# A change to a kernel

A Trainium2 kernel in Tile for eight cores. Each change is traced through the code before it is run; then its result is given, and at the end why.

## The inputs

From the reference program:

~~~python
D_MODEL = 1024
BATCH = 1
SEQ = 512
DEPTH = 2
GRID_W = 64
CTX_LEN = 256
N_MIXERS = 2
N_A = (DEPTH + 1) // 2
N_B = DEPTH // 2
MLA_HEADS = 8
QK_NOPE = 128
QK_ROPE = 64
V_DIM = 128
QK_DIM = QK_NOPE + QK_ROPE
Q_LORA = 384
KV_LORA = 256
ROPE_THETA = 10000.0
Q_BLOCK = 128
GM_CHUNK = 128
GM_GROUPS = 8
GM_HALF = 2 * D_MODEL
GM_GROUP_DIM = GM_HALF // GM_GROUPS
FFN_HIDDEN = 4 * D_MODEL
N_MOD = 6
EPS = 1e-6
kernel_name = "hybrid_mla_gmlp_prefix_dit"
_drawn_inputs = setup_float32
def setup_float32(seed: int = 0) -> dict:
    key = jax.random.key(0)
    ks = jax.random.split(key, 32)
    D = D_MODEL
    def nrm(k, shape, scale):
        return jax.random.normal(k, shape, jnp.float32) * scale
    def gain(k, shape):
        return 1.0 + 0.05 * jax.random.normal(k, shape, jnp.float32)
    return {
        "x": nrm(ks[0], (BATCH, SEQ, D), 1.0),
        "c": nrm(ks[1], (BATCH, D), 1.0),
        "ctx": nrm(ks[2], (BATCH, CTX_LEN, D), 1.0),
        "c_ctx": nrm(ks[3], (D,), 1.0),
        "ada_w": nrm(ks[4], (DEPTH, D, N_MOD * D), 0.5 * D ** -0.5),
        "ada_b": nrm(ks[5], (DEPTH, N_MOD * D), 0.01),
        "norm_mix_g": gain(ks[6], (DEPTH, D)),
        "norm_ffn_g": gain(ks[7], (DEPTH, D)),
        "mla_wq_a": nrm(ks[8], (N_A, D, Q_LORA), D ** -0.5),
        "mla_q_a_norm": gain(ks[9], (N_A, Q_LORA)),
        "mla_wq_b": nrm(ks[10], (N_A, Q_LORA, MLA_HEADS * QK_DIM), Q_LORA ** -0.5),
        "mla_wkv_a": nrm(ks[11], (N_A, D, KV_LORA + QK_ROPE), D ** -0.5),
        "mla_kv_a_norm": gain(ks[12], (N_A, KV_LORA)),
        "mla_wkv_b": nrm(ks[13], (N_A, KV_LORA, MLA_HEADS * (QK_NOPE + V_DIM)), KV_LORA ** -0.5),
        "mla_q_norm": gain(ks[14], (N_A, QK_DIM)),
        "mla_k_norm": gain(ks[15], (N_A, QK_DIM)),
        "mla_wo": nrm(ks[16], (N_A, MLA_HEADS * V_DIM, D), (MLA_HEADS * V_DIM) ** -0.5),
        "gm_w_in": nrm(ks[17], (N_B, D, 2 * GM_HALF), D ** -0.5),
        "gm_ln_g": gain(ks[18], (N_B, GM_HALF)),
        "gm_ln_b": nrm(ks[19], (N_B, GM_HALF), 0.02),
        "gm_ws": nrm(ks[20], (N_B, GM_GROUPS, GM_CHUNK, GM_CHUNK), GM_CHUNK ** -0.5),
        "gm_bs": gain(ks[21], (N_B, GM_GROUPS, GM_CHUNK)),
        "gm_w_out": nrm(ks[22], (N_B, GM_HALF, D), GM_HALF ** -0.5),
        "ffn_w1": nrm(ks[23], (DEPTH, D, FFN_HIDDEN), D ** -0.5),
        "ffn_w2": nrm(ks[24], (DEPTH, FFN_HIDDEN, D), FFN_HIDDEN ** -0.5),
    }
def setup_float32(seed=0):
    import zlib
    import numpy as np
    out = dict(_drawn_inputs(seed))
    spreads = {}
    factors = {'ctx': 5.172,
     'norm_mix_g': 3.273,
     'mla_q_a_norm': 8.0,
     'mla_kv_a_norm': 8.0,
     'mla_q_norm': 8.0,
     'mla_k_norm': 8.0,
     'gm_ln_g': 5.787,
     'gm_ln_b': 25.782,
     'gm_bs': 5.685,
     'norm_ffn_g': 4.388}
    for name, (base, spread) in spreads.items():
        noise = np.random.default_rng([zlib.crc32(name.encode()), seed]).standard_normal(out[name].shape)
        drawn = base * np.exp(spread * noise) if base else spread * noise
        out[name] = __import__('jax').numpy.asarray(drawn.astype(out[name].dtype))
    for name, factor in factors.items():
        out[name] = (out[name] * factor).astype(out[name].dtype)
    return out
def setup_inputs():
    return {k: jnp.asarray(v).astype(jnp.bfloat16) for k, v in setup_float32(0).items()}
~~~

## The kernel

This version passes the check below. Parts that the changes do not touch are left out, as marked.

~~~python
from contextlib import ExitStack
import numpy as np
import concourse.bass as bass
from concourse import mybir
BF = mybir.dt.bfloat16
F16 = mybir.dt.float16
F32 = mybir.dt.float32
I32 = mybir.dt.int32
AF = mybir.ActivationFunctionType
OP = mybir.AluOpType
AX = mybir.AxisListType
EPS = 1e-6
QSC = 1.0 / 16.0
def input_shard_spec():
    a = ("core_a", "core_b", "hbm")
    return {
        "ctx": (None, a, None),
        "c": (None, a),
        "c_ctx": (a,),
        "ada_w": (None, a, None),
        "ffn_w1": (None, None, a),
        "ffn_w2": (None, a, None),
# ... lines 23 to 30 left out
def _rope_table():
    tok = np.arange(512)
    row, col = (tok // 64).astype(np.float32), (tok % 64).astype(np.float32)
    inv = (np.float32(10000.0) ** (-np.arange(0, 32, 2, dtype=np.float32) / 32)).astype(np.float32)
    ar, ac = row[:, None] * inv[None], col[:, None] * inv[None]
    ang = np.concatenate([ar, ar, ac, ac], axis=-1)
    return np.concatenate([np.cos(ang).T, np.sin(ang).T], axis=0).astype(np.float32)
def _const_table():
    import ml_dtypes
    out = np.zeros((128, 384), np.float32)
    out[:, 0:128] = np.eye(128)
    e = np.eye(64)
    out[:, 128:256] = np.block([[e, e], [e, e]])
    p = np.zeros((64, 64))
    for j in range(64):
        p[j ^ 16, j] = 1
    out[0:64, 256:384] = np.concatenate([e, p], axis=1)
    return out.astype(ml_dtypes.bfloat16)
def kernel(tc, ins, outs):
    nc = tc.nc
    V, A, G, PE, SY = nc.vector, nc.scalar, nc.gpsimd, nc.tensor, nc.sync
    rope_d = nc.inline_tensor(_rope_table(), name="rope_tab")
    const_d = nc.inline_tensor(_const_table(), name="const_tab")
    ET = mybir.EngineType
    def dep(inst, on, why):
        tc.add_manual_dep(inst.ins, on.ins.name,
                          mybir.DependencyInfo(mybir.DependencyClass.Sync, mybir.DependencyReason.DATA), reason=why)
    with tc.sbuf_pool(name="wts", bufs=1) as wp, tc.sbuf_pool(name="work", bufs=2) as wk, \
# ... lines 59 to 61 left out
        def T(shape, dt, name):
            return wp.tile(shape, dt, name=name)
        def M(shape, dt, name, bufs=1):
            return mp.tile(shape, dt, name=name, bufs=bufs)
        def W(shape, dt, name):
            return wk.tile(shape, dt, name=name)
        def bank(name="bk"):
            return ps.tile([128, 512], F32, name=name, tag="bank", bufs=4)
        def dbank(name="db"):
            return ps.tile([128, 1024], F32, name=name, tag="dbank", bufs=2)
# ... lines 72 to 80 left out
        hr = [[[T([128, 8, 32, 4], F16, f"hr{i}{s}{h}") for h in range(2)] for s in range(2)] for i in range(2)]
        pr = [[[T([128, 8, 4, 32], BF, f"pr{i}{s}{h}") for h in range(2)] for s in range(2)] for i in range(2)]
        pieces = ((0, 2), (2, 2), (4, 2), (6, 1), (7, 1))
        prq = [T([128, 2, 128 * n], BF, f"prq{q}") for q, (_, n) in enumerate(pieces)]
# ... lines 85 to 88 left out
        shared = [m1r, m2r, m3r, m4r, kvr, kpr, pesr, qr, *orr, wo, f0, *lnr, *prq]
        for grp in (hr, pr):
            for i in range(2):
                for s in range(2):
# ... lines 93 to 106 left out
        def kp(ap):
            return ap.rearrange("(k p) f -> p k f", p=128)
        def col(ap):
            return ap.rearrange("(p o) -> p o", o=1)
        V.memset(pesr[:], 0.0)
        with tc.collective(replica_groups=[list(range(8))], shared_outs=[t[:] for t in shared], sems=46) as cc, \
                tc.manual_schedule(engines={ET.PE, ET.Pool, ET.DVE, ET.Activation, ET.SP}):
            sem_i = [0]
            def bcast(out, in_, repeat=None, rearrange=None, before=None, wait=True):
                if before is None:
                    s, n, outs_ = cc.sems[sem_i[0]], 0, []
                    sem_i[0] += 1
                else:
                    s, n, outs_ = before
                kw = dict(repeat=repeat) if repeat else dict(rearrange=rearrange)
                inc = cc.remote_dma_broadcast_einops(out, in_, remote_sem=s, **kw)
                if not wait:
                    return s, n + inc, outs_ + [out]
                cc.wait_inc(s, n + inc, acquire=outs_ + [out])
            def load(out, in_, gate=None):
                i = SY.dma_start(out=out, in_=in_)
                if gate is not None:
                    dep(i, gate, "load gate")
                return i
# ... lines 131 to 172 left out
            def rstd_act(out, ms, scale):
                A.activation(out, ms, AF.Ln, bias=epsc[:], scale=scale)
                A.activation(out, out, AF.Exp, scale=-0.5)
            def warm(pool, n, w=512):
                p = pool()
                for _ in range(n):
                    PE.matmul(p[:, 0:w], lhsT=onb[:], rhs=one5[:, 0:w], start=True, stop=True)
# ... lines 180 to 193 left out
            pv = ps.tile([128, 1024], BF, name="pv", tag="bank", bufs=4)
# ... lines 195 to 204 left out
            A.activation(f0[0:96, 0, :], xs[:], AF.Square, accum_out=xrs[:])
            A.activation(xrs[:], xrs[:], AF.Ln, bias=epsc[0:96, :], scale=1.0 / 1024)
            A.activation(xrs[:], xrs[:], AF.Exp, scale=-0.5)
            px = ps.tile([128, 8, 96], BF, name="px", tag="bank", bufs=4)
# ... lines 209 to 222 left out
            pv = ps.tile([128, 1024], BF, name="pv", tag="bank", bufs=4)
            warm(bank, 3, 256)
            PE.transpose(pv[:, 0:37], rows[:], idb[0:37, 0:37])
            pv2 = ps.tile([128, 1024], BF, name="pv2", tag="bank", bufs=4)
# ... lines 227 to 236 left out
            def rot_cols(eng, t, base, lo, hi):
                src = t[:, lo:hi, base:base + 64].rearrange("p k (g h i) -> p k g h i", g=2, h=2)
                dst = t[:, lo:hi, base + 64:base + 128].rearrange("p k (g h i) -> p k g h i", g=2, h=2)
                eng.tensor_scalar(dst[:, :, :, 0, :], src[:, :, :, 1, :], -1.0, None, OP.mult)
                eng.tensor_copy(dst[:, :, :, 1, :], src[:, :, :, 0, :])
# ... lines 242 to 251 left out
            for k in range(5, 8):
                A.activation(hT[:, k, 0:64], xr[:, k, 0:64], AF.Identity, bias=m1f[:, k, 0:1], scale=g1f[:, k, 0:1])
                if k == 5:
                    A.activation(hT[:, k, 64:96], xr[:, k, 64:96], AF.Identity, bias=m1f[:, k, 1:2], scale=g1f[:, k, 1:2])
                else:
                    G.tensor_scalar(hT[:, k, 64:96], xr[:, k, 64:96], g1f[:, k, 1:2], m1f[:, k, 1:2], OP.mult, OP.add)
# ... lines 258 to 273 left out
            for k in ko:
                if k == 4:
                    PE.matmul(pg[:, 0:2], lhsT=perm, rhs=gcol[:], start=True, stop=True)
                for t in range(3):
                    PE.matmul(pkv[:, 96 * t:96 * t + 96], lhsT=wa[:, k, 384 + 128 * t:512 + 128 * t],
                              rhs=hT[:, k, :], start=(k == 0 and t == 0), stop=(k == 4 and t == 2))
            gpe = T([128, 2], F32, "gpe")
            V.tensor_copy(gpe[:], pg[:, 0:2])
# ... lines 282 to 291 left out
            def qproj(t):
                for k in range(8):
                    PE.matmul(pq[:, 64 * t:64 * t + 64], lhsT=wa[:, k, 128 * t:128 * t + 128],
                              rhs=hT[:, k, 0:64], start=(k == 0), stop=(k == 7))
# ... lines 296 to 335 left out
                def __init__(self, w, nb, recv, lo, name, alloc):
                    self.w, self.nb, self.recv, self.lo, self.name = w, nb, recv, lo, name
                    self.p = alloc()
                def mms(self, lo, hi):
                    for j in range(lo, hi):
                        PE.matmul(self.p[:, j:j + 1], lhsT=self.w[:, 128 * j:128 * j + 128], rhs=cT[:, 0:1],
                                  start=True, stop=True)
                def send(self):
                    nb, lo = self.nb, self.lo
                    sm = T([128, nb], F32, self.name + "s")
                    V.scalar_tensor_tensor(sm[:], bcol[:, lo:lo + nb], 0.125, self.p[:, 0:nb], OP.mult, OP.add)
                    bcast(self.recv[:], sm[:], repeat="R p f -> S p R f")
            def modsum(nb, recv, name):
                m = T([128, nb], F32, name)
                V.tensor_reduce(out=m[:], in_=recv[:].rearrange("p r f -> p f r"), axis=AX.X, op=OP.add)
                return m
# ... lines 352 to 354 left out
            def ffn_views(t, l):
                w1, w2 = kp(ins["ffn_w1"][l]), kp(ins["ffn_w2"][l])
                tv = t[:, 0:4, :].rearrange("p a b -> p (a b)").rearrange("p (k f) -> p k f", k=8)
                return tv, t[:, 4:8, :], w1, w2
            w10, w20, w1d, w2d = ffn_views(f0, 0)
            def load_w10(j, gate=None):
                load(w10[:, 2 * j:2 * j + 2, :], w1d[:, 2 * j:2 * j + 2, :], gate)
# ... lines 362 to 370 left out
            def load_ada3(j, gate=None):
                load(ada3[:, 1024 * j:1024 * j + 1024], ins["ada_w"][1, :, 1024 * j:1024 * j + 1024], gate)
            def ktok(b, g):
                return kpr[:, :, 32 * g:32 * g + 32] if b == 2 else kvr[:, :, b, 32 * g:32 * g + 32]
# ... lines 375 to 394 left out
            def qmm(s, h):
                for b in range(3):
                    PE.matmul(pq_[s][:, 256 * h:256 * h + 256], lhsT=wqb[:, b, 128 * h:128 * h + 128],
                              rhs=qr[:, :, b, 32 * s:32 * s + 32], start=(b == 0), stop=(b == 2))
# ... lines 399 to 401 left out
            def kstat(g):
                o = slice(256 * g, 256 * g + 256)
                p = pks[:, o] if g < 2 else pk2[:, 0:256]
                PE.matmul(p, lhsT=onb[:], rhs=sqk[:, o], start=True, stop=False)
                PE.matmul(p, lhsT=e0[:], rhs=pesr[:, :, 32 * g:32 * g + 32], start=False, stop=True)
            qmm(0, 0)
            kstat(0)
            kstat(1)
            A.activation(rk[:, kcols[0]], pks[:, kcols[0]], AF.Ln, bias=epsc[:], scale=1.0 / 192)
            qmm(0, 1)
            kstat(2)
            A.activation(rk[:, kcols[1]], pk2[:, 0:256], AF.Ln, bias=epsc[:], scale=1.0 / 192)
            qmm(1, 0)
            qmm(1, 1)
# ... lines 416 to 419 left out
            def qnope(s):
                o = slice(256 * s, 256 * s + 256)
                V.tensor_copy(qn[:, o], pq_[s][:, 0:256])
                G.tensor_tensor(sqn[:, o], qn[:, o], qn[:, o], OP.mult)
            def qrope(s):
                o = slice(256 * s, 256 * s + 256)
                V.tensor_tensor(qp[:, o], pq_[s][:, 256:512], tabq[:, o], OP.mult)
                A.activation(sqp[:, o], pq_[s][0:64, 256:512], AF.Square)
# ... lines 428 to 435 left out
            def scores(t):
                S = dbank()
                for g in range(3):
                    PE.matmul(S[:, 256 * g:256 * g + 256], lhsT=qn[:, 128 * t:128 * t + 128],
                              rhs=kn[:, 256 * g:256 * g + 256], start=True, stop=False)
                    PE.matmul(S[:, 256 * g:256 * g + 256], lhsT=qp[:, 128 * t:128 * t + 128], rhs=ktok(2, g),
                              start=False, stop=True)
                Ss[t] = S
            def top(t):
                Sp = mp.tile([128, 768], F32, name="Sp", bufs=2)
                mx = wk.tile([128, 1], F32, name="mx")
                V.tensor_tensor_reduce(out=Sp[:], in0=Ss[t][:, 0:768], in1=rk[:], scale=1.0, scalar=-3.0e38,
                                       op0=OP.mult, op1=OP.max, accum_out=mx[:])
                nmx = wk.tile([128, 1], F32, name="nmx")
                V.tensor_scalar(nmx[:], mx[:], srq[t // 2][:, t % 2:t % 2 + 1], -1.0, OP.mult, OP.mult)
                Sps[t], nms[t] = Sp, nmx
            def expo(t):
                P = mp.tile([128, 768], F16, name="P", bufs=3)
                sm = M([128, 1], F32, f"sm{t}")
                A.activation(P[:], Sps[t][:], AF.Exp, bias=nms[t][:], scale=srq[t // 2][:, t % 2:t % 2 + 1], accum_out=sm[:])
                Ps[t] = (P, sm)
            def normp(t):
                sm = Ps[t][1]
                V.reciprocal(sm[:], sm[:])
                dgs[t] = M([128, 128], F16, f"dgs{t}")
                if t == 3:
                    A.activation(dgs[t][:], idf[:], AF.Copy, scale=sm[:])
                else:
                    G.tensor_scalar(dgs[t][:], idf[:], sm[:], None, OP.mult)
            def flip(t, pp):
                s, u = divmod(t, 2)
                if u == 0:
                    PTs[s] = mp.tile([128, 6, 256], F16, name="PT", bufs=2)
                for b in range(6):
                    PE.transpose(pp[:, b, :], Ps[t][0][:, 128 * b:128 * b + 128], idf[:])
                return pp
            def values(s):
                po = bank()
                for b in (4, 5, 0, 1, 2, 3):
                    PE.matmul(po[:, 0:256], lhsT=vv[:, b, :], rhs=PTs[s][:, b, :], start=(b == 4), stop=(b == 3))
                return po
            rss = {}
            def scaled(s):
                pb = bank()
                for u in range(2):
                    PE.matmul(pb[:, 128 * u:128 * u + 128], lhsT=onh1[:], rhs=dgs[2 * s + u][:], start=True, stop=True)
                rs = W([128, 256], F32, "rs")
                A.copy(rs[:], pb[:, 0:256])
                rss[s] = rs
            def normed(s, po):
                i = V.tensor_tensor(osb[:, 256 * s:256 * s + 256], po[:, 0:256], rss[s][:], OP.mult)
                bcast(orr[s][:], osb[:, 256 * s:256 * s + 256].rearrange("p (r t) -> p r t", r=8),
                      rearrange="R p S f -> S p R f")
                return i
            pqs = [bank(), bank()]
            srq = [M([128, 2], F32, f"srq{s}") for s in range(2)]
            def qstat(s):
                for t in range(2):
                    o = slice(256 * s + 128 * t, 256 * s + 128 * t + 128)
                    PE.matmul(pqs[s][:, t:t + 1], lhsT=sqn[:, o], rhs=onb[:, 0:1], start=True, stop=False)
                    PE.matmul(pqs[s][:, t:t + 1], lhsT=sqp[:, o], rhs=onb[0:64, 0:1], start=False, stop=True)
                A.activation(srq[s][:], pqs[s][:, 0:2], AF.Ln, bias=epsc[:], scale=1.0 / 192)
                A.activation(srq[s][:], srq[s][:], AF.Exp, bias=lnqs[:], scale=-0.5)
            scores(0)
            qstat(0)
# ... lines 501 to 510 left out
            def vmm(js):
                for j in js:
                    g, h = divmod(j, 2)
                    for b in range(2):
                        PE.matmul(pvs[j // 4][:, 128 * (j % 4):128 * (j % 4) + 128],
                                  lhsT=ckc[:, b, g, 128 * h:128 * h + 128],
                                  rhs=wkvb[:, b, 128:256], start=(b == 0), stop=(b == 1))
# ... lines 518 to 522 left out
            def pbank():
                return ps.tile([128, 6, 128], F16, name="pp", tag="bank", bufs=4)[:]
# ... lines 525 to 538 left out
            pt = ps.tile([128, 2048], F16, name="db", tag="dbank", bufs=2)
# ... lines 540 to 558 left out
            def project1(u, pw, bs):
                for b in bs:
                    for h in range(8):
                        PE.matmul(pw[:, 32 * b:32 * b + 32], lhsT=wo[:, h, 512 * u + 128 * b:512 * u + 128 * b + 128],
                                  rhs=orr[1][:, h, :], start=(h == 0), stop=(h == 7))
            def gated1(u, pw):
                o = slice(4 * u, 4 * u + 4)
                x1t = W([128, 128], F32, "red")[:].rearrange("p (a b) -> p a b", a=4)
                V.tensor_tensor(x1t, pw[:, 0:128].rearrange("p (a b) -> p a b", a=4),
                                m2[:, o].unsqueeze(2).broadcast_to([128, 4, 32]), OP.mult)
                V.tensor_tensor(x1[1][:, o, :], x1t, xT[:, o, 32:64], OP.add)
            def project(s):
                for b in range(8):
                    pw = bank()
                    for h in range(8):
                        PE.matmul(pw[:, 0:32], lhsT=wo[:, h, 128 * b:128 * b + 128], rhs=orr[s][:, h, :],
                                  start=(h == 0), stop=(h == 7))
                    V.scalar_tensor_tensor(x1[s][:, b, :], pw[:, 0:32], m2[:, b:b + 1],
                                           xT[:, b, 32 * s:32 * s + 32], OP.mult, OP.add)
            project(0)
            class Norm:
                def __init__(self, s, x, gain, shift, dst, *pb):
                    self.pb = pb
                    self.s, self.x, self.gain, self.shift, self.dst = s, x, gain, shift, dst
                    self.sq = W([128, 8, 32], BF, "sq")
                def square(self, h):
                    A.activation(self.sq[:, 4 * h:4 * h + 4, :], self.x[:, 4 * h:4 * h + 4, :], AF.Square)
                def xgain(self):
                    self.xg = W([128, 8, 32], F32, "xg")
                    G.tensor_tensor(self.xg[:], self.x[:], self.gain.unsqueeze(2).broadcast_to([128, 8, 32]), OP.mult)
                def rstd_a(self):
                    pn = bk[0](*self.pb)
                    for k in range(8):
                        PE.matmul(pn[:, 0:32], lhsT=onb[:], rhs=self.sq[:, k, :], start=(k == 0), stop=(k == 7))
                    r = W([128, 32], F32, "nr")
                    rstd_act(r[:], pn[:, 0:32], 1.0 / 1024)
                    self.r = r[:]
                def rstd_p1(self):
                    self.pn = pn = bk[0](*self.pb)
                    for k in range(8):
                        PE.matmul(pn[0:32, 0:1], lhsT=self.sq[:, k, :], rhs=onb[:, 0:1], start=(k == 0), stop=(k == 7))
                def rstd_p1b(self):
                    ms = W([32, 1], F32, "ms")
                    V.tensor_scalar(ms[:], self.pn[0:32, 0:1], 1.0 / 1024, EPS, OP.mult, OP.add)
                    rt = W([32, 1], F32, "rt")
                    G.tensor_tensor(rt[:], ms[:], half[0:32, 0:1], OP.pow)
                    self.rt = rt
                def diag(self):
                    self.dg = W([32, 32], F16, "dg")
                    V.tensor_scalar(self.dg[:], idf[0:32, 0:32], self.rt[:], None, OP.mult)
                def rstd_p2(self):
                    PE.matmul(self.pn[:, 64:96], lhsT=onh, rhs=self.dg[:], start=True, stop=True)
                    self.r = self.pn[:, 64:96]
                def send(self, h):
                    lo, n = [(0, 4), (4, 4)][h] if len(self.dst) == 2 else [(0, 2), (2, 2), (4, 4)][h]
                    o = slice(lo, lo + n)
                    xn = W([128, 4, 32], F32, "xn")[:, 0:n, :]
                    V.tensor_tensor(xn, self.xg[:, o, :], self.r.unsqueeze(1).broadcast_to([128, n, 32]), OP.mult)
                    hs = W([128, 32, n], F16, f"hs{lo}{n}")
                    i = V.tensor_tensor(hs[:].rearrange("p t k -> p k t"), xn,
                                        self.shift[:, o].unsqueeze(2).broadcast_to([128, n, 32]), OP.add)
                    bcast(self.dst[h][:].rearrange("p r t k -> p r (t k)"), hs[:].rearrange("p t k -> p (t k)"),
                          repeat="R p f -> S p R f")
                    return i
            def start_norm(n):
                n.square(0)
                n.square(1)
                n.xgain()
            def reduce_v(dst, x, recv, h):
                t = W([128, 128], F32, "red")
                V.tensor_reduce(out=t[:], in_=recv[h][:].rearrange("p r a b -> p (a b) r"), axis=AX.X, op=OP.add)
                V.tensor_tensor(dst[:, 4 * h:4 * h + 4, :].rearrange("p a b -> p (a b)"), t[:],
                                x[:, 4 * h:4 * h + 4, :].rearrange("p a b -> p (a b)"), OP.add)
            def mids(n, x, recv):
                def first():
                    reduce_v(n.x, x, recv, 0)
                    n.square(0)
                def second():
                    reduce_v(n.x, x, recv, 1)
                def third():
                    n.square(1)
                    n.xgain()
                return first, second, third
            shf0, gff0 = m2[:, 8:16], m2[:, 24:32]
            hflat = hr[0][0][0][:].rearrange("p r t k -> p (r t k)")
            hA0 = [hflat[:, 512 * q:512 * q + 512].rearrange("p (r t k) -> p r t k", r=8, t=32) for q in range(2)] + [hr[0][0][1]]
            nA = Norm(0, x1[0], gf[0][:], shf0, hA0)
            start_norm(nA)
            pw0 = bank()
            project1(0, pw0, range(3))
            nA.rstd_a()
            pw1 = bank()
            project1(0, pw0, range(3, 4))
            project1(1, pw1, range(4))
            nA.send(0)
            nA.send(1)
            g = nA.send(2)
            for j in range(1, 4):
                load(w20[:, j:j + 1, :], w2d[:, j:j + 1, :], gate=g if j == 1 else None)
# ... lines 658 to 667 left out
            def bank2(i):
                return pp2.tile([128, 512], F32, name=f"k{i}", tag=f"k{i}", bufs=1)
# ... lines 670 to 673 left out
            def L(shape, dt, name, bufs=1):
                return lp.tile(shape, dt, name=name, bufs=bufs)
# ... lines 676 to 680 left out
            def hview(h, k):
                t, j = (h[k // 4], k % 4) if len(h) == 2 else (h[min(k // 2, 2)], k % 4 if k > 3 else k % 2)
                return t[:, :, :, j].rearrange("p r t -> p (r t)")
            class Out:
                def __init__(self, w, src, nk, gate, dst):
                    self.w, self.src, self.nk, self.gate, self.dst = w, src, nk, gate, dst
                def piece(self, q, banks):
                    b0, nb = pieces[q]
                    n = 128 * nb
                    part = W([128, 2, n], BF, f"pq{q}")
                    ps_ = [bank2(i) for i in banks]
                    two = len(ps_) > 1
                    outs_ = [ps_[a][:, 0:n] if two else ps_[0][:, n * a:n * a + n] for a in range(2)]
                    wq = self.w[:, :, 128 * b0:128 * b0 + n] if b0 < 4 else w2g[:, :, 128 * (b0 - 4):128 * (b0 - 4) + n]
                    kss = [range(0, 2), range(2, 4)] if two else [range(4)]
                    for ks in kss:
                        for a in range(2):
                            for k in ks:
                                PE.matmul(outs_[a], lhsT=self.src[:, k, 128 * a:128 * a + 128], rhs=wq[:, k, :],
                                          start=(k == 0), stop=(k == 3))
                    if b0 < 4:
                        for a in range(2):
                            i = V.tensor_tensor(part[:, a, :], outs_[a], grow[:, 128 * b0:128 * b0 + n], OP.mult)
                    elif two:
                        i = A.copy(part[:, 0, :], outs_[0])
                        V.tensor_copy(part[:, 1, :], outs_[1])
                    else:
                        i = A.copy(part[:].rearrange("p a f -> p (a f)"), ps_[0][:, 0:2 * n])
                    bcast(self.dst[q][:], part[:], rearrange="R (S t) a f -> S (R t) a f")
                    return i
                def mms(self, ps_, h, bbs, ks):
                    for k in ks:
                        for bb in bbs:
                            b = 4 * h + bb
                            PE.matmul(ps_[bb][:, 0:256], lhsT=self.w[:, k, 128 * b:128 * b + 128],
                                      rhs=self.src[:, k, :], start=(k == 0), stop=(k == self.nk - 1))
                def evac(self, ps_, h):
                    part = W([128, 8, 4, 32], BF, f"part{h}")
                    for bb in range(4):
                        b = 4 * h + bb
                        o = part[:, :, bb, :]
                        i = ps_[bb][:, 0:256].rearrange("p (r t) -> p r t", r=8)
                        if bb % 2 == 0:
                            A.activation(o, i, AF.Copy, scale=self.gate[:, b:b + 1])
                        else:
                            last = V.tensor_scalar(o, i, self.gate[:, b:b + 1], None, OP.mult)
                    bcast(self.dst[h][:].rearrange("p r a b -> p r (a b)"), part[:].rearrange("p r a b -> p r (a b)"),
                          rearrange="R p S f -> S p R f")
                    return last
                def half(self, h, banks, hook=None):
                    ps_ = [bank2(i) for i in banks]
                    self.mms(ps_, h, range(4), [0, 1])
                    if self.nk == 4:
                        if hook is not None:
                            hook()
                        for bb in range(4):
                            self.mms(ps_, h, [bb], [2, 3])
                    return self.evac(ps_, h)
                def half_by_tokens(self, h, banks):
                    part = by_tokens(W([128, 8, 4, 32], BF, f"part{h}"))
                    ps_ = [bank2(i) for i in banks]
                    for k in range(self.nk):
                        for a in range(2):
                            PE.matmul(ps_[a][:], lhsT=self.src[:, k, 128 * a:128 * a + 128],
                                      rhs=self.w[:, k, 512 * h:512 * h + 512], start=(k == 0), stop=(k == self.nk - 1))
                    last = V.tensor_copy(part[:, 0, :], ps_[0][:])
                    A.copy(part[:, 1, :], ps_[1][:])
                    bcast(by_tokens(self.dst[h]), part, rearrange="R (S t) a f -> S (R t) a f")
                    return last
                def both(self, banks0, banks1):
                    p0, p1 = [bank2(i) for i in banks0], [bank2(i) for i in banks1[:2]]
                    self.mms(p0, 0, range(4), [0])
                    self.mms(p1, 1, range(2), [0])
                    self.mms(p0, 0, range(4), [1])
                    self.evac(p0, 0)
                    p1 += [bank2(i) for i in banks1[2:]]
                    self.mms(p1, 1, range(2, 4), [0])
                    self.mms(p1, 1, range(4), [1])
                    self.evac(p1, 1)
            s16 = T([128, 16], BF, "s16")
            s16f = W([128, 16], F32, "s16f")
            V.tensor_reduce(out=s16f[:], in_=idb.rearrange("p (r t) -> p t r", r=8), axis=AX.X, op=OP.add)
            V.tensor_copy(s16[:], s16f[:])
            def by_tokens(t):
                return t[:].rearrange("p r a b -> p (r a b)").rearrange("p (a f) -> p a f", a=2)
            def reduce_tokens(dst, x, recv, gate, h, pb):
                p, o = bank2(pb), slice(4 * h, 4 * h + 4)
                for b in range(4):
                    for a in range(2):
                        PE.matmul(p[:, 32 * b + 16 * a:32 * b + 16 * a + 16],
                                  lhsT=by_tokens(recv[h])[:, a, 128 * b:128 * b + 128], rhs=s16[:], start=True, stop=True)
                t = W([128, 4, 32], F32, "redt")
                V.tensor_tensor(t[:], p[:, 0:128].rearrange("p (a b) -> p a b", b=32),
                                gate[:, o].unsqueeze(2).broadcast_to([128, 4, 32]), OP.mult)
                V.tensor_tensor(dst[:, o, :], t[:], x[:, o, :], OP.add)
            def reduce_add(dst, x, recv, h, pb):
                p = bank2(pb)
                for r in range(8):
                    PE.matmul(p[:, 0:128], lhsT=idb, rhs=recv[h][:, r, :, :].rearrange("p a b -> p (a b)"),
                              start=(r == 0), stop=(r == 7))
                V.tensor_tensor(dst[:, 4 * h:4 * h + 4, :].rearrange("p a b -> p (a b)"), p[:, 0:128],
                                x[:, 4 * h:4 * h + 4, :].rearrange("p a b -> p (a b)"), OP.add)
            def ffn_in(w1, h, banks, mid=None, early=None, by_half=False, late=None):
                hid = W([128, 4, 256], BF, "hid")
                p = [bank2(i) for i in banks]
                def mms(m, kh, ks=None):
                    for k in ks or range(4 * kh, 4 * kh + 4):
                        PE.matmul(p[m][:, 0:256], lhsT=w1[:, k, 128 * m:128 * m + 128], rhs=hview(h, k),
                                  start=(k == 0), stop=(k == 7))
                def evac(m):
                    rl = wk.tile([128, 256], F16, name=f"rl{m % 2}", bufs=1)
                    o, i = rl[:], p[m][:, 0:256]
                    if by_half:
                        o = o.rearrange("p (a r t) -> p r a t", a=2, r=8)
                        i = i.rearrange("p (r a t) -> p r a t", a=2, r=8)
                    A.activation(o, i, AF.Relu)
                    if m < 2:
                        A.activation(hid[:, m, :], rl[:], AF.Square)
                    else:
                        V.tensor_tensor(hid[:, m, :], rl[:], rl[:], OP.mult)
                if mid is not None:
                    mid[0]()
                for ks in [range(4)] if len(h) == 2 else [range(2), range(2, 4)]:
                    for m in range(4):
                        mms(m, 0, ks)
                if early is not None:
                    early()
                for m in range(2):
                    mms(m, 1)
                evac(0)
                if mid is not None:
                    mid[1]()
                evac(1)
                mms(2, 1)
                evac(2)
                if late is not None:
                    late()
                mms(3, 1)
                evac(3)
                if mid is not None:
                    mid[2]()
                return hid
            x2 = [T([128, 8, 32], F32, f"x2{s}") for s in range(2)]
            x3 = [T([128, 8, 32], F32, f"x3{s}") for s in range(2)]
            gin = kp(ins["gm_w_in"][0, :, bass.ds(pid * 256, 256)])
            gin2 = kp(ins["gm_w_in"][0, :, bass.ds(pid * 256 + 2048, 256)])
            gates = []
            def send_b():
                nB.rstd_a()
                nB.send(0)
                gates.append(nB.send(1))
            hidA = ffn_in(w10, hA0, (4, 5, 6, 7), early=send_b)
            g = gates[0]
            load(wsr[:], ins["gm_ws"][0, 0], gate=g)
            load(bst[1:2, :], ins["gm_bs"][0])
            load(lbt[0:1, :], ins["gm_ln_b"][:])
            load(lng[:], ins["gm_ln_g"][:].broadcast_to([128, 256]))
            load(win[:, :, 256:512], gin2)
            m3 = modsum(24, m3r, "m3")
            gm = T([128, 8], F32, "gmg")
            V.scalar_tensor_tensor(gm[:], m3[:, 8:16], 1.0, mixg[1], OP.add, OP.mult)
            outA = Out(w20, hidA, 4, gff0, pr[0][0])
            load(win[:, :, 0:256], gin, gate=outA.half(0, (1, 2, 3, 0)))
            g = outA.half(1, (4, 5, 6, 7))
            for j in range(2):
                load(ada4[:, 1536 * j:1536 * j + 1536], ins["ada_w"][1, :, 3072 + 1536 * j:4608 + 1536 * j],
                     gate=g if j == 0 else None)
            load(wout[:], kp(ins["gm_w_out"][0]))
            def load_f1(j, g):
                for i in (2 * j, 2 * j + 1):
                    if i < 4:
                        load(w11[:, 2 * i:2 * i + 2, :], w1e[:, 2 * i:2 * i + 2, :], gate=g)
                    else:
                        load(w21[:, i - 4:i - 3, :], w2e[:, i - 4:i - 3, :], gate=g)
            nA = Norm(0, x2[0], gm[:], m3[:, 0:8], hr[1][0], 0)
            hidB = ffn_in(w10, hr[0][1], (0, 1, 2, 3), mids(nA, x1[0], pr[0][0]))
            wsT = T([128, 128], F16, "wsT")
            brr = T([128, 128], F16, "brr")
            bll = T([128, 256], F16, "bll")
            outB = Out(w20, hidB, 4, gff0, pr[0][1])
            def send_norm(n):
                n.rstd_a()
                n.send(0)
                n.send(1)
            def norm_and_spatial():
                send_norm(nA)
                pws = pp2.tile([128, 1024], BF, name="k1", tag="k1", bufs=1)
                PE.transpose(pws[:, 0:128], wsr[:], idb)
                A.copy(wsT[:], pws[:, 0:128])
            load_f1(0, outB.half(0, (4, 5, 6, 7), norm_and_spatial))
            V.memset(brr[:], 0.0)
            V.memset(bll[:], 0.0)
            V.tensor_copy(bll[0:2, :], lbt[:])
            V.tensor_copy(brr[0:2, :], bst[:])
            outB.half(1, (2, 3, 0, 1))
            prw = bank2(4)
            PE.matmul(prw[0:1, 0:128], lhsT=onh1[:, 0:1], rhs=wsT[:], start=True, stop=True)
            V.tensor_copy(brr[0:1, :], prw[0:1, 0:128])
            A.preload_act_table_set("gelu_and_others")
            epsl = T([128, 1], F32, "epsl")
            V.memset(epsl[:], 2048.0 * EPS)
            class Gmlp:
                def __init__(self, s, pv, pu, px):
                    self.pvb, self.pub, self.pxb = pv, pu, px
                    self.s, self.h = s, hr[1][s]
                    self.uu = L([128, 512], BF, "uu", 2)
                def u(self, c, ks=range(8)):
                    if c == 0:
                        self.pu = bank2(self.pub)
                    o = slice(256 * c, 256 * c + 256)
                    for k in ks:
                        PE.matmul(self.pu[:, o], lhsT=win[:, k, 128 * c:128 * c + 128],
                                  rhs=hview(self.h, k), start=(k == 0), stop=(k == 7))
                    if ks[-1] == 7:
                        A.activation(self.uu[:, o], self.pu[:, o], AF.Gelu)
                def v(self, split):
                    pv_ = [bank2(i) for i in self.pvb]
                    gv = L([128, 2, 256], F16, "gv", 2)
                    st = W([128, 4], F32, "st")
                    junk = L([128, 256], F16, "junk", 2)
                    self.vg = L([128, 2, 256], F16, "vg", 2)
                    for n, ks in split:
                        for k in ks:
                            PE.matmul(pv_[n][:, 0:256], lhsT=hview(self.h, k)[:, 128 * n:128 * n + 128],
                                      rhs=win[:, k, 256:512], start=(k == 0), stop=(k == 7))
                    for n in range(2):
                        A.activation(gv[:, n, :], pv_[n][:, 0:256], AF.Gelu, accum_out=st[:, n:n + 1])
                        last = V.tensor_tensor_reduce(out=junk[:], in0=gv[:, n, :], in1=gv[:, n, :], scale=1.0,
                                               scalar=EPS * 256, op0=OP.mult, op1=OP.add, accum_out=st[:, 2 + n:3 + n])
                    bcast(lnr[self.s][:], st[:], repeat="R p f -> S p R f")
                    for n in range(2):
                        V.tensor_tensor(self.vg[:, n, :], gv[:, n, :], lng[:], OP.mult)
                    return last
                def bias(self):
                    self.pmx = [bank2(i) for i in self.pxb]
                    for c in range(2):
                        for n in range(2):
                            PE.matmul(self.pmx[c][:, 128 * n:128 * n + 128],
                                      lhsT=bll[:, 128 * c:128 * c + 128], rhs=brr[:],
                                      start=(n == 0), stop=False)
                def norm(self, other):
                    tot = W([128, 4], F32, "tot")
                    i = V.tensor_reduce(out=tot[:], in_=lnr[self.s][:].rearrange("p r f -> p f r"), axis=AX.X, op=OP.add)
                    if self.s == 0:
                        load_f1(2, i)
                    ng = W([128, 2], F32, "lsq")
                    V.scalar_tensor_tensor(ng[:], tot[:, 0:2], -1.0 / 2048, tot[:, 0:2], OP.mult, OP.mult)
                    var = W([128, 2], F32, "var")
                    for n in range(2):
                        V.scalar_tensor_tensor(var[:, n:n + 1], tot[:, 2 + n:3 + n], ng[:, n:n + 1], epsl[:], OP.add, OP.max)
                    rst = W([128, 2], F32, "rst")
                    G.tensor_tensor(rst[:], var[:], half[:], OP.pow)
                    mn = W([128, 2], F32, "mn")
                    V.tensor_scalar(mn[:], tot[:, 0:2], -1.0 / 2048, None, OP.mult)
                    other.rstd_p1b()
                    self.vn = L([128, 2, 256], F16, "vnc", 2)
                    V.scalar_tensor_tensor(self.vn[:, 0, :], lng[:], mn[:, 0:1], self.vg[:, 0, :], OP.mult, OP.add)
                    V.tensor_scalar(self.vn[:, 1, :], lng[:], mn[:, 1:2], None, OP.mult)
                    self.ws = L([128, 2, 128], F16, "wss", 2)
                    for n in range(2):
                        V.tensor_scalar(self.ws[:, n, :], wsT[:], rst[:, n:n + 1], 2048.0 ** 0.5, OP.mult, OP.mult)
                    other.diag()
                def mix(self, c):
                    if c == 0:
                        self.pd = L([128, 2, 256], BF, "prod", 2)
                    for n in range(2):
                        o = self.pmx[c][:, 128 * n:128 * n + 128]
                        for v in [self.vn] if n == 0 else [self.vg, self.vn]:
                            PE.matmul(o, lhsT=v[:, n, 128 * c:128 * c + 128], rhs=self.ws[:, n, :], start=False,
                                      stop=(n == 1 and v is self.vn))
                    o, m, u = self.pd[:, c, :], self.pmx[c][:, 0:256], self.uu[:, 256 * c:256 * c + 256]
                    if self.s == 0:
                        o = o.rearrange("p (a r t) -> p r a t", a=2, r=8)
                        m, u = [i.rearrange("p (r a t) -> p r a t", a=2, r=8) for i in (m, u)]
                    V.tensor_tensor(o, m, u, OP.mult)
            gg = m3[:, 16:24]
            ga, gb = Gmlp(0, (5, 6), 7, (1, 2)), Gmlp(1, (4, 6), 0, (2, 3))
            halves = [(0, range(4)), (1, range(4)), (0, range(4, 8)), (1, range(4, 8))]
            reduce_v(x2[1], x1[1], pr[0][1], 0)
            load_f1(1, ga.v(halves))
            ga.u(0)
            reduce_add(x2[1], x1[1], pr[0][1], 1, 4)
            nB = Norm(1, x2[1], gm[:], m3[:, 0:8], hr[1][1], 0)
            start_norm(nB)
            ga.u(1, range(4))
            ga.bias()
            nB.rstd_p1()
            ga.u(1, range(4, 8))
            ga.norm(nB)
            mod4 = Modulation(ada4, 24, m4r, 72, "m4", lambda: bank2(3))
            mod4.mms(0, 14)
            ga.mix(0)
            ga.mix(1)
            nB.rstd_p2()
            nB.send(0)
            mod4.mms(14, 24)
            mod4.send()
            nB.send(1)
            outA = Out(wout, ga.pd, 2, gg, pr[1][0])
            outA.half_by_tokens(0, (4, 5))
            load_f1(3, outA.half_by_tokens(1, (1, 2)))
            m4 = modsum(24, m4r, "m4")
            V.scalar_tensor_tensor(gf[1][:], m4[:, 8:16], 1.0, ffng[1], OP.add, OP.mult)
            gb.v(halves)
            reduce_tokens(x3[0], x2[0], pr[1][0], gg, 0, 5)
            reduce_tokens(x3[0], x2[0], pr[1][0], gg, 1, 7)
            nA = Norm(0, x3[0], gf[1][:], m4[:, 0:8], hr[0][0], 1)
            start_norm(nA)
            gb.u(0)
            nA.rstd_p1()
            gb.bias()
            gb.u(1, range(6))
            gb.norm(nA)
            gb.mix(0)
            gb.u(1, range(6, 8))
            nA.rstd_p2()
            nA.send(0)
            gb.mix(1)
            nA.send(1)
            gff1 = m4[:, 16:24]
            gdg = L([128, 8, 128], BF, "gdg")
            grow = L([128, 1024], BF, "grow")
            w2g = L([128, 4, 512], BF, "w2g")
            for b in range(8):
                G.tensor_scalar(gdg[:, b, :], idb, gff1[:, b:b + 1], None, OP.mult)
            sel = L([128, 2, 32], BF, "sel")
            G.memset(sel[:], 0.0)
            outB = Out(wout, gb.pd, 2, gg, pr[1][1])
            outB.both((4, 5, 6, 7), (2, 0, 3, 1))
            A.preload_act_table_set("natural_log_exp_and_others")
            nB = Norm(1, x3[1], gf[1][:], m4[:, 0:8], hr[0][1], 4)
            def gate_rows():
                for h, b in ((1, 0), (0, 5)):
                    p = bank2(b)
                    PE.matmul(p[:], lhsT=onb[:], rhs=gdg[:, 4 * h:4 * h + 4, :].rearrange("p b f -> p (b f)"),
                              start=True, stop=True)
                    A.copy(grow[:, 512 * h:512 * h + 512], p[:])
            hidA = ffn_in(w11, hr[0][0], (4, 5, 6, 7), mids(nB, x2[1], pr[1][1]))
            outA = Out(w21, hidA, 4, gff1, pr[0][0])
            outA.half(0, (0, 1, 2, 3), lambda: send_norm(nB))
            outA.half(1, (5, 6, 7, 4))
            gate_rows()
            for k in range(4):
                G.tensor_tensor(w2g[:, k, :], w21[:, k, 512:1024], grow[:, 512:1024], OP.mult)
            xhi = L([128, 8, 32], BF, "xhi")
            G.tensor_copy(xhi[:], x3[1][:])
            for a in range(2):
                G.tensor_copy(sel[:, a, 16 * a:16 * a + 16], s16[:])
            def store(s, lo, hi, gate=None):
                i = SY.dma_start(out=outs[0][0, 256 * s:256 * s + 256, lo:hi].rearrange("(r p) f -> p r f", p=32),
                                 in_=outr[s][0:32, :, lo:hi])
                if gate is not None:
                    dep(i, gate, "store gate")
            def tokens(s, xf, lo, n, eng, pb):
                pf = pp2.tile([32, n, 128], BF, name=f"k{pb}", tag=f"k{pb}", bufs=1)
                for b in range(n):
                    PE.transpose(pf[:, b, :], xf[:, lo + b, :], idb)
                of = wk.tile([32, 128 * n], BF, name=f"of{n}{lo}", bufs=1)
                i = eng(of[:], pf[:].rearrange("p a b -> p (a b)"))
                bcast(outr[s][0:32, :, 128 * lo:128 * lo + 128 * n], of[:], repeat="R p f -> S p R f")
                return i
            xf = [T([128, 8, 32], BF, "xf0")]
            hidB = ffn_in(w11, hr[0][1], (1, 2, 3, 0), [lambda: reduce_v(xf[0], x3[0], pr[0][0], 0),
                                          lambda: reduce_v(xf[0], x3[0], pr[0][0], 1), lambda: None],
                           by_half=True, late=lambda: tokens(0, xf[0], 0, 4, A.copy, 4))
            outB = Out(w21, hidB, 4, gff1, prq)
            tokens(0, xf[0], 4, 4, A.copy, 5)
            store(0, 0, 512)
            outB.piece(0, (6, 7))
            store(0, 512, 768, outB.piece(1, (0, 1)))
            store(0, 768, 1024, outB.piece(2, (2, 3)))
            outB.piece(3, (4,))
            outB.piece(4, (5, 1))
            def final_start(q, b):
                p, (b0, nb) = bank2(b), pieces[q]
                for j in range(nb):
                    PE.matmul(p[0:32, 128 * j:128 * j + 128], lhsT=xhi[:, b0 + j, :], rhs=idb,
                              start=(j == 0), stop=False)
                return p
            def final(q, p, eng, **kw):
                b0, nb = pieces[q]
                n = 128 * nb
                for a in range(2):
                    PE.matmul(p[0:32, 0:n], lhsT=sel[:, a, :], rhs=prq[q][:, a, :], start=False, stop=(a == 1))
                of = wk.tile([32, n], BF, name=f"off{q}", bufs=1)
                i = eng(of[:], p[0:32, 0:n])
                return i, bcast(outr[1][0:32, :, 128 * b0:128 * b0 + n], of[:], repeat="R p f -> S p R f", **kw)
            for q, b in enumerate((6, 7, 0)):
                final(q, final_start(q, b), A.copy)
            p3, p4 = final_start(3, 4), final_start(4, 5)
            g, half_sent = final(3, p3, V.tensor_copy, wait=False)
            store(1, 0, 256, g)
            store(1, 256, 512)
            final(4, p4, A.copy, before=half_sent)
            store(1, 512, 768)
            store(1, 768, 1024)
~~~

## The check

Each version is built for the chip and then run in the instruction-level simulator with its race detector on. The run must end, and the outputs must be finite and agree with the reference within bounds. A version can fail by a data race, a semaphore race, a deadlock, NaN or inf, wrong values, a read of memory that it has not written, or a refusal by the build. The simulator fills memory that was never written with NaN and refuses most reads of bytes that still belong to an earlier tile. Tile gives a tile its slot at its first write; tiles of one tag take their slots in the order in which the code first writes them, while other ready work may be reordered; a deadlock over slots is found when the kernel is built.

## Change 1, to the kernel above

~~~diff
--- before.py
+++ after.py
@@ -885,7 +885,7 @@
                     self.s, self.h = s, hr[1][s]
                     self.uu = L([128, 512], BF, "uu", 2)
                 def u(self, c, ks=range(8)):
-                    if c == 0:
+                    if c == 0 and ks[0] == 0:
                         self.pu = bank2(self.pub)
                     o = slice(256 * c, 256 * c + 256)
                     for k in ks:
@@ -893,7 +893,7 @@
                                   rhs=hview(self.h, k), start=(k == 0), stop=(k == 7))
                     if ks[-1] == 7:
                         A.activation(self.uu[:, o], self.pu[:, o], AF.Gelu)
-                def v(self, split):
+                def v(self, split, hook=None):
                     pv_ = [bank2(i) for i in self.pvb]
                     gv = L([128, 2, 256], F16, "gv", 2)
                     st = W([128, 4], F32, "st")
@@ -903,6 +903,8 @@
                         for k in ks:
                             PE.matmul(pv_[n][:, 0:256], lhsT=hview(self.h, k)[:, 128 * n:128 * n + 128],
                                       rhs=win[:, k, 256:512], start=(k == 0), stop=(k == 7))
+                    if hook is not None:
+                        hook()
                     for n in range(2):
                         A.activation(gv[:, n, :], pv_[n][:, 0:256], AF.Gelu, accum_out=st[:, n:n + 1])
                         last = V.tensor_tensor_reduce(out=junk[:], in0=gv[:, n, :], in1=gv[:, n, :], scale=1.0,
@@ -981,15 +983,19 @@
             load_f1(3, outA.half_by_tokens(1, (1, 2)))
             m4 = modsum(24, m4r, "m4")
             V.scalar_tensor_tensor(gf[1][:], m4[:, 8:16], 1.0, ffng[1], OP.add, OP.mult)
-            gb.v(halves)
-            reduce_tokens(x3[0], x2[0], pr[1][0], gg, 0, 5)
-            reduce_tokens(x3[0], x2[0], pr[1][0], gg, 1, 7)
             nA = Norm(0, x3[0], gf[1][:], m4[:, 0:8], hr[0][0], 1)
-            start_norm(nA)
-            gb.u(0)
+            def reduce_a(h, pb):
+                reduce_tokens(x3[0], x2[0], pr[1][0], gg, h, pb)
+                nA.square(h)
+            gb.v(halves, lambda: reduce_a(0, 5))
+            gb.u(0, range(4))
+            reduce_a(1, 7)
+            nA.xgain()
+            gb.u(0, range(4, 8))
+            gb.bias()
+            gb.u(1, range(4))
             nA.rstd_p1()
-            gb.bias()
-            gb.u(1, range(6))
+            gb.u(1, range(4, 6))
             gb.norm(nA)
             gb.mix(0)
             gb.u(1, range(6, 8))
~~~

### Trace

1. Hunks in order.
 - `Gmlp.u`: the allocation `self.pu = bank2(self.pub)` now also needs `ks[0] == 0`. It touches tag k7 for `ga` and k0 for `gb`.
 - `Gmlp.v`: new argument `hook=None`.
 - `Gmlp.v`: `hook()` is called after the `pv_` matmuls and before the two Gelu activations. For `gb` it sits between the k4/k6 writes and their reads.
 - Main body: `nA` is built before `gb.v`. A helper `reduce_a(h, pb)` does `reduce_tokens` plus `nA.square(h)`. `reduce_a(0, 5)` is the hook. `gb.u(0)` is split 0..3 and 4..7 around `reduce_a(1, 7)` and `nA.xgain()`. `gb.bias()` moves ahead of `nA.rstd_p1()`. `gb.u(1, range(6))` is split 0..3 and 4..5 around `nA.rstd_p1()`. Banks: k0, k1, k2, k3, k4, k5, k6, k7. Tags sq, xg and redt are touched.

2. Do the `u` calls allocate exactly once and evacuate exactly once? For `ga`, `ga.u(0)` has `ks = range(8)`, so `ks[0]` is 0 and k7 is taken; `ga.u(1, ...)` has c = 1, so no allocation. For `gb`, `u(0, range(4))` allocates k0. `u(0, range(4, 8))` has `ks[0]` = 4 and keeps `self.pu`. With the old condition the second call would have replaced the tile, and the new test prevents that. `if ks[-1] == 7` is false for 3, true for 7, false for 3 and 5, and true for the later `gb.u(1, range(6, 8))`. So there is one Gelu per c, and k covers 0..7 once for each c: 4+4, and 4+2+2.

3. Does the accumulation in k0 survive the splitting? Both halves of `pu` lie in one 2 KiB bank: c = 0 in columns 0..255, c = 1 in 256..511. The Trainium skill's PSUM page says a start matmul clears the written-bits of the whole bank in its quadrants. The c = 0 group runs k = 0..3, then k = 4..7, and only then does `gb.u(1, range(4))` issue its start at k = 0. No c = 0 matmul follows that clear, and clearing leaves data alone, so the Gelu of columns 0..255 reads whole sums. Between the c = 0 pieces, PE runs `reduce_a(1, 7)` on k7. Between the c = 1 pieces it runs `rstd_p1` on `bk[0](*self.pb)` with pb = 1; the assignment of `bk[0]` is left out, but `pb` and the tile use match `bank2(1)`. No foreign start lands in k0.

4. The Gelu of columns 0..255 on ScalarE runs while `gb.u(1, range(4))` wants to write the same bank. Is that a bank collision? Both touch one tile, and Tile's bank tracker orders a same-bank pair of two engines within a tensor. `gb.bias()` now lies between them on PE, which only makes the gap wider.

5. Bank reuse, tag by tag, each with bufs=1.
 - k4, k6: `gb.v` follows `half_by_tokens(0, (4, 5))`, whose k4 is read by `V.tensor_copy`, and `ga.v` with k6 read by a Gelu. Unchanged.
 - k5: the hook's `reduce_tokens(..., 0, 5)` follows `A.copy(part[:, 1, :], ps_[1][:])`, earlier in ScalarE's order.
 - k7: earlier owner `ga`'s `pu`, last read by `ga`'s Gelu and the hold ends there; the product uses `self.uu`, not `pu`.
 - k0: earlier owner is `nB`'s `pn`, last read by VectorE in `nB.send(1)`. That precedes everything here and needs nothing later.
 - k1: `half_by_tokens(1, (1, 2))`, read by VectorE's copy. k2: read by `A.copy`. k3: `mod4`'s bank, read in `mod4.send()`.
 Every releasing read is written before the new claimant's first write, so no slot wait points forward.

6. Does the hook make a cycle among engines? Orders as written:
 - PE: pv matmuls (16), 8 matmuls into k5, `u(0)` k 0..3, 8 into k7, `u(0)` k 4..7, bias, `u(1)` k 0..3, `rstd_p1`, `u(1)` k 4..5.
 - VectorE: two ops of `reduce_a(0)`, two `tensor_tensor_reduce`, two `vg` products, two ops of `reduce_a(1)`, then `norm`.
 - ScalarE: square(0), Gelu n=0, Gelu n=1, square(1), Gelu of c = 0.
 Square(0) waits for VectorE's add, which waits for PE's k5 matmuls, which follow the pv matmuls. No pv matmul waits for ScalarE's new square. The Gelus need only the pv banks. `reduce_a(1)` on VectorE follows the `tensor_tensor_reduce` ops, which need the Gelus, which need square(0): a forward chain. PE's `u(0)` k 4..7 waits on nothing from VectorE beyond what was already satisfied. No cycle closes.

7. Across cores: `reduce_a(0)` now stands before this core's send of `lnr[1]`. Could all cores wait on each other? It needs `pr[1][0][0]` from all eight cores. Those are sent by `outA.half_by_tokens(0, (4, 5))`, written before `gb.v` on every core, and `outA` depends on `ga` and `lnr[0]`, never on `lnr[1]`. `reduce_a(1)` needs `pr[1][0][1]`, likewise sent earlier. Each core can therefore reach its `lnr[1]` send.

8. Semaphores: `bcast` draws `cc.sems[sem_i[0]]` in call order. Neither `reduce_tokens` nor `square`, `xgain`, `u` or `bias` sends anything, so the sequence lnr[1], then `nA.send(0)`, `nA.send(1)` keeps its indices. Each wait still covers the buffer its `acquire` names; `pr[1][0]` is read after its own broadcast call.

9. New names and moved reads. `nA` exists before the hook is called and is not rebound between the two `reduce_a` calls. `gf[1]` is written by `V.scalar_tensor_tensor(gf[1][:], ...)` just above, before `xgain`. `square(0)` reads `x3[0][:, 0:4]` and `square(1)` reads 4:8, matching the halves `reduce_tokens` writes via `o = slice(4 * h, 4 * h + 4)`. `xgain` reads both halves after `reduce_a(1, 7)`. `rstd_p1` reads sq k = 0..7 after both squares. The removed `start_norm(nA)` was exactly square(0), square(1), xgain, so nothing is dropped.

10. Rotating tags: sq and xg have two buffers. The sq slot that `nA` reuses belonged to the `Norm` on `x2[0]`, whose matmul readers finished long before. Redt also has two, each read at once by the next VectorE op. First-write order among Norm objects is unchanged: `nB` on `x2[1]`, then `nA` on `x3[0]`, then `nB` on `x3[1]`.

11. `bias()` ahead of `rstd_p1`: the n = 0 start clears k2 (then k3) and n = 1 with start False finds clear bits and overwrites its own columns. `mix` accumulates later with start False on the same banks. No other start enters k2 or k3 until `outB.both`. The Gelu table holds: Square between Gelus already occurred in the earlier text, and results do not depend on it, since a load precedes any activation that needs one.

12. Remote overwrites: `nA.send` rewrites `hr[0][0]` on peers. It still depends on `x3[0]`, hence on all peers' `pr[1][0]`, which come after their first FFN reads of that buffer. The moved reads weaken nothing there, and `pr[1][0]` is not rewritten afterwards.

13. Weighing: no fault was found. The riskiest access is the second half of `gb.u(0)` into k0 after an interruption; it is closed by `if c == 0 and ks[0] == 0` and by c = 1's start coming only after k = 7 of c = 0. The second risk, a wait ring through the hook, closes because `pr[1][0]` is sent before `gb.v`. The forecast is a pass with unchanged values.

Verdict before the run: it passes the check (chance of passing: 95 in 100).

### Result

The version passed the check.

## Why change 1 passed

A near version read memory that it had not written, or went out of bounds:

~~~text
concourse.bass_interp.WorkerFailure: Worker process crashed during simulation: 2 (exit code 1), 3 (exit code 1), 6 (exit code 1), 8 (exit code 1)
Worker 2 raised RuntimeError: Attempt to read data for psum tensor k0_1522 (id: 100) accessed memory that's potentially conflicting with
- k0_1502 (line 669, id: 98)
(The other workers' errors are in this exception's `raised`, and on stderr.)
~~~

From that version to this one:

~~~diff
--- before.py
+++ after.py
@@ -886,5 +886,5 @@
                     self.uu = L([128, 512], BF, "uu", 2)
                 def u(self, c, ks=range(8)):
-                    if c == 0:
+                    if c == 0 and ks[0] == 0:
                         self.pu = bank2(self.pub)
                     o = slice(256 * c, 256 * c + 256)
~~~

The risky spot is `gb.u(0)`, now issued in two parts. `u` used to take a bank whenever `c == 0`, so the second part, `gb.u(0, range(4, 8))`, would rebind `self.pu` to a fresh `k0` tile. Of the c = 0 sum that tile would receive only k = 4..7, without a start, while k = 0..3 stayed in the abandoned one. The line that keeps it right is `if c == 0 and ks[0] == 0:`. It allocates on the first part only, so eight matmuls accumulate in one tile, and the Gelu under `if ks[-1] == 7` reads that tile.

The near version differs in that line alone. Its message names psum tensor `k0_1522`, whose read conflicts with `k0_1502`: two tiles of one tag with one slot. Likely `k0_1522` is the second `self.pu` and `k0_1502` the first, and the refused read is either the Gelu's or an accumulating matmul's; the message does not name the instruction.

The rule is the code's and the check's: each `bank2` call makes a new tile on a bufs=1 tag, and most reads of an earlier tile's bytes through a later one are refused. The hook before the Gelus adds only forward dependencies, because `pr[1][0]` is sent by both `outA.half_by_tokens` calls before `gb.v`.

On a chip. No chip run of this version is shown, and a pass in the simulator leaves that open.

The trace in hindsight. The forecast was right. Step 2 decided it: one allocation at `ks[0] == 0`, and eight k values before each Gelu. It also said the old condition "would have replaced the tile", which the near run bears out. Step 3 keeps the two column groups of `k0` from breaking each other.

Step 4 is false where it says that `gb.bias()` now lies between the two and "only makes the gap wider". Before the change both `nA.rstd_p1()` and `gb.bias()` stood between `gb.u(0)` and `gb.u(1, range(6))`; now only `gb.bias()` does, so the gap is narrower. The order still holds, because it rests on Tile's tracking of the bank and not on the gap. Step 5 is right about k0: `outA.half_by_tokens` uses (4, 5) and (1, 2), so `nB`'s `pn` is the earlier owner, and `nB.rstd_p2` makes `self.r` a view of it that VectorE last reads in `nB.send(1)`.

Step 3 leaned on the left-out assignment of `bk[0]`, and said so. The result settles the doubts over slots and cycles for the build and the simulator.

To carry over: when a call that accumulates into PSUM is split into several calls over k, check that the tile is allocated only once, no later than in the call that holds the start matmul, and that the evacuation runs only after the last k.
